# A change to a kernel

A Trainium2 kernel in raw Bass for eight cores. Each change is traced through the code before it is run; then its result is given, and at the end why.

## The inputs

From the reference program:

~~~python
D_MODEL = 1024
BATCH = 8
SEQ = 4096
DEPTH = 1
CHUNK = 64
SUB = 16
N_SUB = CHUNK // SUB
HG_DK = 128
HG_HEADS = D_MODEL // HG_DK
HG_DV = D_MODEL // HG_HEADS
HG_WIDTH = HG_HEADS * HG_DK
HG_VWIDTH = HG_HEADS * HG_DV
CONV_WIDTH = D_MODEL
CONV_TAPS = 31
FFN_HIDDEN = -(-8 * D_MODEL // (3 * 256)) * 256
DEEPNORM_ALPHA = (2 * DEPTH) ** 0.25
DEEPNORM_BETA = (8 * DEPTH) ** -0.25
LN_EPS = 1e-5
IN_WIDTH = 2 * HG_WIDTH + 2 * HG_VWIDTH + 2 * CONV_WIDTH + 2 * D_MODEL
IN_SPLITS = [HG_WIDTH,
             2 * HG_WIDTH,
             2 * HG_WIDTH + HG_VWIDTH,
             2 * HG_WIDTH + 2 * HG_VWIDTH,
             2 * HG_WIDTH + 2 * HG_VWIDTH + CONV_WIDTH,
             2 * HG_WIDTH + 2 * HG_VWIDTH + 2 * CONV_WIDTH,
             2 * HG_WIDTH + 2 * HG_VWIDTH + 2 * CONV_WIDTH + D_MODEL]
kernel_name = "hgrn2_conformer_conv_gated_hybrid"
def setup_inputs(seed: int = 0) -> dict:
    key = jax.random.key(seed)
    ks = jax.random.split(key, 20)
    f32 = jnp.float32
    def nrm(k, shape, scale):
        return jax.random.normal(k, shape, f32) * scale
    return {
        "x": jax.random.normal(ks[0], (BATCH, SEQ, D_MODEL), f32),
        "w_in": nrm(ks[1], (DEPTH, D_MODEL, IN_WIDTH), D_MODEL ** -0.5),
        "lb_param": nrm(ks[2], (DEPTH + 1, HG_WIDTH), 0.1),
        "hg_norm_g": 1.0 + nrm(ks[3], (DEPTH, HG_DV), 0.01),
        "w_hg_out": nrm(ks[4], (DEPTH, HG_VWIDTH, D_MODEL), HG_VWIDTH ** -0.5),
        "conv_w": nrm(ks[5], (DEPTH, CONV_TAPS, CONV_WIDTH), CONV_TAPS ** -0.5),
        "conv_b": nrm(ks[6], (DEPTH, CONV_WIDTH), 0.01),
        "conv_ln_g": 1.0 + nrm(ks[7], (DEPTH, CONV_WIDTH), 0.01),
        "conv_ln_b": nrm(ks[8], (DEPTH, CONV_WIDTH), 0.01),
        "w_conv_out": nrm(ks[9], (DEPTH, CONV_WIDTH, D_MODEL), CONV_WIDTH ** -0.5),
        "w_out": nrm(ks[10], (DEPTH, D_MODEL, D_MODEL), D_MODEL ** -0.5 * DEEPNORM_BETA),
        "ln1_g": 1.0 + nrm(ks[11], (DEPTH, D_MODEL), 0.01),
        "ln1_b": nrm(ks[12], (DEPTH, D_MODEL), 0.01),
        "w_ffn_in": nrm(ks[13], (DEPTH, D_MODEL, 2 * FFN_HIDDEN), D_MODEL ** -0.5),
        "w_ffn_out": nrm(ks[14], (DEPTH, FFN_HIDDEN, D_MODEL), FFN_HIDDEN ** -0.5 * DEEPNORM_BETA),
        "ln2_g": 1.0 + nrm(ks[15], (DEPTH, D_MODEL), 0.01),
        "ln2_b": nrm(ks[16], (DEPTH, D_MODEL), 0.01),
    }
~~~

## The kernel

This version passes the check below. Parts that the changes do not touch are left out, as marked.

~~~python
import itertools
import numpy as np
from contextlib import ExitStack
import concourse.bass as bass
import concourse.mybir as mybir
from concourse.bass_utils import run_bass_kernel_spmd
F32 = mybir.dt.float32
BF16 = mybir.dt.bfloat16
AF = mybir.ActivationFunctionType
ALU = mybir.AluOpType
D = 1024
NH = 8
FFN = 2816
NFF = FFN // 128
TAPS = 31
ALPHA = 2.0 ** 0.25
LN_EPS = 1e-5
RMS_EPS = LN_EPS * 128.0
N_CORES = 8
SEQ = 4096
TS = 512
TW = 158
CG = 16
UW = 33
PAGE = 128
XLAT = 0.1
OVERLAP = {"act": 0.09, "dve": 0.085, "pool": 0.05}
DMA_LAT = {"sp": 2.4, "pool": 4.4}
DMA_SHARE = {"sp": 0.37, "pool": 0.63}
STATS = False
CBIAS = 0
CLEAD = 4
TAILM = 4
MA = 0
TAILN = 1
TBIAS = 0
NW1 = 12
NWARM = 40
NW2 = 27
NCAST = 23
PP_N = 48
CST_N = 132
TAB_N = 128 * 1266
class Queues:
    def __init__(self):
        self.now = 0.0
        self.left = {"sp": [], "pool": []}
    @staticmethod
    def rates(left):
        both = bool(left["sp"]) and bool(left["pool"])
        return {q: (DMA_SHARE[q] if both else 1.0) for q in left if left[q]}
    def run(self, left, now, until):
        while True:
            r = self.rates(left)
            if not r:
                return max(now, until)
            q = min(r, key=lambda k: left[k][0] / r[k])
            step = left[q][0] / r[q]
            if now + step > until:
# ... lines 60 to 66 left out
    def issue(self, q, t, work):
        if t > self.now:
            self.now = self.run(self.left, self.now, t)
        self.left[q].append(work)
        left = {k: list(v) for k, v in self.left.items()}
        now = self.now
        while left[q]:
            r = self.rates(left)
            step = min(left[k][0] / r[k] for k in r)
            now = self.run(left, now, now + step + 1e-9)
        return now + DMA_LAT[q]
class Prog:
    ENGS = ("pe", "act", "dve", "pool", "sp")
    SAME_SYNC = ("act", "dve", "pool")
    TBL_US = 2.5
    PRIO_US = 0.01
    def __init__(self):
        self.ops = []
        self.lastw = {}
        self.readers = {}
        self.dsem_count = {}
        self.epoch = 0
        self.bias = 0
    def add(self, eng, fn, reads=(), writes=(), dsem=None, dur=0.3, lat=0.0, tbl=None, prio=0, nb=0, alts=None):
        i = len(self.ops)
        deps = set()
        for r in reads:
            w = self.lastw.get(r)
            if w is not None:
                deps.add(w)
        for w_ in writes:
            lw = self.lastw.get(w_)
            if lw is not None:
                deps.add(lw)
            deps.update(self.readers.get(w_, ()))
        deps.discard(i)
        for r in reads:
            self.readers.setdefault(r, {})[i] = None
        for w_ in writes:
            self.lastw[w_] = i
            self.readers[w_] = {}
        op = dict(eng=eng, fn=fn, deps=deps, dsem=dsem, sig=False, dval=None, ep=self.epoch,
                  dur=dur, lat=lat, tbl=tbl, prio=i + prio + self.bias, nb=nb, alts=alts)
        if dsem is not None:
            self.dsem_count[dsem] = self.dsem_count.get(dsem, 0) + 16
            op["dval"] = self.dsem_count[dsem]
        self.ops.append(op)
        return i
    def list_schedule(self):
        ops = self.ops
        n = len(ops)
        body = [i for i in range(n) if ops[i]["fn"] is not None]
        tailops = [i for i in range(n) if ops[i]["fn"] is None]
        succ = [[] for _ in range(n)]
        indeg = [0] * n
        last_d = {}
        for i in body:
            ds = set(ops[i]["deps"])
            k = ops[i]["dsem"]
            if k is not None:
                if k in last_d:
                    ds.add(last_d[k])
# ... lines 129 to 137 left out
        def make_ready(i):
            for e_ in (ops[i]["alts"] or (ops[i]["eng"],)):
                ready[e_].append(i)
# ... lines 141 to 146 left out
        while left:
            best = None
            for e in self.ENGS:
                lst = ready[e]
                if not lst:
                    continue
                t_e = max(eng_free[e], min(ready_t[i] for i in lst))
# ... lines 154 to 157 left out
            if e == "act":
                i = min(lst, key=lambda q: (max(t_e, ready_t[q]) + self.PRIO_US * ops[q]["prio"] +
                                            (self.TBL_US if ops[q]["tbl"] not in (None, tbl_cur) else 0.0)))
                t_e = max(t_e, ready_t[i])
            else:
                i = min((q for q in lst if ready_t[q] <= t_e + 1e-9), key=lambda q: ops[q]["prio"])
            op = ops[i]
            if op["alts"]:
                for e_ in op["alts"]:
                    ready[e_].remove(i)
                op["fn"], op["dur"] = op["alts"][e]
                op["eng"], op["alts"] = e, None
            else:
                lst.remove(i)
            dur = op["dur"]
            if e == "act" and op["tbl"] is not None and op["tbl"] != tbl_cur:
                dur += 1.3
                tbl_cur = op["tbl"]
            eng_free[e] = t_e + dur - (0.0 if op["dsem"] else OVERLAP.get(e, 0.0))
            fin = t_e + dur
            if op["dsem"]:
                fin = queues.issue(e, t_e, op["nb"])
            makespan = max(makespan, fin)
            op["t"], op["fin"] = t_e, fin
            order.append(i)
            left -= 1
            for j in succ[i]:
                indeg[j] -= 1
                lat = (0.03 if e != "pe" else 0.0) if ops[j]["eng"] == e and op["dsem"] is None else XLAT
                if fin + lat > ready_t[j]:
                    ready_t[j] = fin + lat
# ... lines 189 to 197 left out
    def finalize(self):
        ops = self.ops
        for op in ops:
            keep = set()
            for d in op["deps"]:
                dop = ops[d]
                if dop["dsem"] is not None:
                    keep.add(d)
                elif dop["eng"] != op["eng"] or op["eng"] in self.SAME_SYNC:
# ... lines 207 to 210 left out
        for op in ops:
            if op["dsem"] is None and op["sig"]:
                k = (op["eng"], op["ep"])
                cnt[k] = cnt.get(k, 0) + 1
# ... lines 215 to 217 left out
        for op in ops:
            need = {}
            for d in op["deps"]:
                dop = ops[d]
                if dop["dsem"] is not None:
                    key, val = ("d", dop["dsem"]), dop["dval"]
                else:
                    key, val = ("e", (dop["eng"], dop["ep"])), dop["sval"]
# ... lines 226 to 233 left out
            op["waits"] = waits
    def emit(self, block, esems, dsems):
        handles = {"pe": block.tensor, "act": block.scalar, "dve": block.vector,
                   "pool": block.gpsimd, "sp": block.sync}
        for ename in self.ENGS:
            myops = [op for op in self.ops if op["eng"] == ename]
            if not myops:
                continue
            def body(eng, myops=myops, ename=ename):
                for op in myops:
                    for (kind, k), val in op["waits"]:
                        eng.wait_ge(dsems[k] if kind == "d" else esems[k], val)
                    if op["fn"] is None:
                        continue
                    inst = op["fn"](eng)
                    if op["dsem"] is not None:
                        inst.then_inc(dsems[op["dsem"]], 16)
                    elif op["sig"]:
                        inst.then_inc(esems[(ename, op["ep"])], 1)
            handles[ename](body)
class Sbuf:
    def __init__(self, nc):
        self.nc = nc
        self.base = (nc.sbuf_base + PAGE - 1) // PAGE * PAGE
        self.end = 229368
        self.names = {}
        self.n = 0
    def at(self, name, off, shape, dt):
        sz = 4 if dt == F32 else 2
        nb = sz
        for d in shape[1:]:
            nb *= d
        assert self.base + off + nb <= self.end, (name, self.base + off + nb - self.end)
        self.n += 1
        nm = f"sb_{name}_{self.n}"
        h = self.nc.alloc_sbuf_tensor_at(nm, shape, dt, offset=self.base + off)
        self.names[h[:].tensor.name] = off
        return h
def build_nc(S):
    NST = S // TS
    NBLK = S // 128
    nc = bass.Bass("TRN2", target_bir_lowering=False)
    def din(name, shape):
        return nc.dram_tensor(name, shape, F32, kind="ExternalInput").ap()
# ... lines 278 to 287 left out
    out_d = nc.dram_tensor("out", [S, D], F32, kind="ExternalOutput").ap()
    w2b_d = nc.dram_tensor("w2b", [NW2, 128, 4096], BF16).ap()
    tabb_t = nc.dram_tensor("tabb", [128, TAB_N // 128], BF16)
    tabb_d = tabb_t.ap()
    tabb_h = tabb_d.tensor
    ons_d = nc.dram_tensor("ons", [NST, 128, 8, TS], BF16).ap()
    ys_d = nc.dram_tensor("ys", [D, S], F32).ap()
    ys_h = ys_d.tensor
    P = Prog()
    A = Sbuf(nc)
    es = ExitStack()
    with es:
        pos = [0]
        def take(nbytes):
            o = pos[0]
            pos[0] += (nbytes + PAGE - 1) // PAGE * PAGE
            return o
        cst = A.at("cst", take(CST_N * 4), [128, CST_N], F32)
        pp = A.at("pp", take(PP_N * 4), [128, PP_N], F32)
        identB = A.at("identB", take(256), [128, 128], BF16)
        ones128 = A.at("ones128", take(256), [128, 128], BF16)
        ones1024 = A.at("ones1024", take(256), [128, 128], BF16)
# ... lines 310 to 327 left out
        to = take(2 * 5120)
# ... lines 329 to 336 left out
        F = [A.at(f"F{i}", take(4096), [128, 2, TS], F32) for i in range(4)]
# ... lines 338 to 347 left out
        U = [A.at(f"U{p}", take(1536), [128, 6, 128], BF16) for p in range(2)]
# ... lines 349 to 353 left out
        def sub(start, end):
            c = [start]
            def f(name, shape, dt):
                nb = 4 if dt == F32 else 2
                for d in shape[1:]:
                    nb *= d
                h = A.at(name, c[0], shape, dt)
                c[0] += (nb + PAGE - 1) // PAGE * PAGE
                assert c[0] <= end, (name, c[0] - end)
                return h
            return f
# ... lines 365 to 370 left out
        R0 = inR("R0", [128, 4, D], F32)
        hT = inR("hT", [128, 8, TS], BF16)
        part = A.at("part", ro + 8192, [128, 8, TS], F32)
        on0 = A.at("on0", ro + 24576, [128, 8, TS], BF16)
# ... lines 375 to 389 left out
        pst = es.enter_context(nc.psum_tensor("pst", [128, 4096], F32))
        psname = {pst[:].tensor.name}
        NEP = 16
        esems = {(e, ep): es.enter_context(nc.semaphore(f"s_{e}_{ep}"))
                 for e in ("pe", "act", "dve", "pool") for ep in range(NEP)}
        dsems = {}
        def keys(ap):
            nm = ap.tensor.name
            dims = [list(d) for d in ap.ap]
            sz = 4 if ap.dtype == F32 else 2
            row = dims[0][0]
            col = ap.offset % row
            if nm in psname:
                last = col + sum(st_ * (n_ - 1) for st_, n_ in dims[1:])
                return [("ps", b) for b in range(col * sz // 2048, last * sz // 2048 + 1)]
            base = A.names[nm]
            dd = []
            for st_, n_ in dims[1:]:
# ... lines 408 to 424 left out
            return [("sb", q) for q in pg]
        def ks(*aps):
            r = []
            for a in aps:
                if a is not None and not isinstance(a, (int, float)):
                    r += keys(a)
            return r
        def fsz(ap):
            n = 1
            for d in ap.shape[1:]:
                n *= d
            return n
        def mmg(lst, er=(), rk=None, fast=True):
            rd, wr, dur = list(er), [], 0.0
            for (o, l, r, s0, s1) in lst:
                if rk is None:
                    rd += ks(l, r)
                wr += ks(o)
                n_ = fsz(r)
                dur += n_ / 2371.0 if n_ >= 128 else 0.0292
            if rk is not None:
                rd += rk
            def fn(e):
                for (o, l, r, s0, s1) in lst:
                    i = e.matmul(o, lhsT=l, rhs=r, start=s0, stop=s1)
                return i
            P.add("pe", fn, rd, set(wr), dur=dur)
        def trg(lst, ident):
            rd, wr = ks(ident), []
            for (o, i_) in lst:
                rd += ks(i_)
                wr += ks(o)
            def fn(e):
                for (o, i_) in lst:
                    i = e.transpose(o, i_, ident)
                return i
            P.add("pe", fn, rd, set(wr), dur=0.056 * len(lst))
        TB = {AF.Tanh: "A", AF.Silu: "A", AF.Ln: "B", AF.Exp: "B", AF.Sigmoid: "C"}
        def act(out, in_, func, scale=None, bias=None, er=(), ew=(), wkeys=None, prio=0):
            kw = {}
            np_ = 0
            if scale is not None:
                kw["scale"] = scale
                np_ += not isinstance(scale, float)
            if bias is not None:
                kw["bias"] = bias
                np_ += not isinstance(bias, float)
            P.add("act", lambda e: e.activation(out=out, in_=in_, func=func, **kw),
                  ks(in_, scale, bias) + list(er), (ks(out) if wkeys is None else wkeys) + list(ew),
                  dur=0.17 + fsz(out) / 1200.0 + 0.1 * np_, tbl=TB.get(func), prio=prio)
        def fast(*aps):
            return all(a.tensor.name not in psname for a in aps)
        def tt_(out, in0, in1, op, eng="dve", wkeys=None):
            d = 0.17 + fsz(out) / 960.0 if eng == "dve" else 0.2 + fsz(out) / 474.0
            P.add(eng, lambda e: e.tensor_tensor(out=out, in0=in0, in1=in1, op=op), ks(in0, in1),
                  ks(out) if wkeys is None else wkeys, dur=d)
        def ts_(out, in0, s1, s2, op0, op1, eng="dve"):
            d = 0.17 + fsz(out) / (1700.0 if fast(in0, out) else 960.0)
            P.add(eng, lambda e: e.tensor_scalar(out=out, in0=in0, scalar1=s1, scalar2=s2, op0=op0, op1=op1),
                  ks(in0, s1, s2), ks(out), dur=d)
        def stt(out, in0, scalar, in1, op0, op1, wkeys=None, er=()):
            P.add("dve", lambda e: e.scalar_tensor_tensor(out=out, in0=in0, scalar=scalar, in1=in1,
                                                          op0=op0, op1=op1), ks(in0, in1, scalar) + list(er),
                  ks(out) if wkeys is None else wkeys, dur=0.17 + fsz(out) / 960.0)
        def cp_any(out, in_, scale=None):
            kw = {} if scale is None else {"scale": scale}
            if scale is None:
                fv = lambda e: e.tensor_copy(out=out, in_=in_)
            else:
                fv = lambda e: e.tensor_scalar(out=out, in0=in_, scalar1=scale, scalar2=None, op0=ALU.mult, op1=ALU.bypass)
            P.add("act", fv, ks(in_), ks(out),
                  alts={"act": (lambda e: e.activation(out=out, in_=in_, func=AF.Copy, **kw), 0.17 + fsz(out) / 1200.0),
                        "dve": (fv, 0.17 + fsz(out) / 960.0)})
        def shifted(out, in_, bias):
            fa = lambda e: e.activation(out=out, in_=in_, func=AF.Identity, bias=bias)
            P.add("act", fa, ks(in_, bias), ks(out), alts={
                "act": (fa, 0.27 + fsz(out) / 1200.0),
                "dve": (lambda e: e.tensor_scalar(out=out, in0=in_, scalar1=bias, scalar2=None, op0=ALU.add, op1=ALU.bypass),
                        0.17 + fsz(out) / 1700.0)})
        def cp(out, in_, eng="dve"):
            if eng == "act":
                P.add("act", lambda e: e.activation(out=out, in_=in_, func=AF.Copy), ks(in_), ks(out),
                      dur=0.17 + fsz(out) / 1200.0)
            else:
                P.add(eng, lambda e: e.tensor_copy(out=out, in_=in_), ks(in_), ks(out),
                      dur=0.17 + fsz(out) / (1920.0 if eng == "dve" and fast(in_, out) else 960.0))
        def memset(ap, v, eng="pool"):
            P.add(eng, lambda e: e.memset(ap, v), [], ks(ap), dur=0.3 + fsz(ap) / 960.0)
        def dma(eng, out, in_, sem, rd=(), wr=(), nbytes=None, prio=0):
            if sem not in dsems:
                dsems[sem] = es.enter_context(nc.semaphore("d_" + sem))
            r_, w_ = list(rd), list(wr)
            if in_.tensor.name in A.names:
                r_ += ks(in_)
            if out.tensor.name in A.names:
                w_ += ks(out)
            P.add(eng, lambda e: e.dma_start(out=out, in_=in_), r_, w_, dsem=sem,
                  dur=0.45 if eng == "sp" else 0.6, prio=prio, nb=nbytes)
        free = {"h": [0, 2, 4], "c": [6, 7]}
        def newps(pool):
            i = free[pool].pop(0)
            return pst[:, i * 512:(i + (2 if pool == "h" else 1)) * 512]
        def relps(pool, *hs):
            for h in hs:
                free[pool].append(keys(h)[0][1])
        cnt = {}
        def rot(name, lst):
            i = cnt.get(name, 0)
            cnt[name] = i + 1
            return lst[i % len(lst)]
        def xload(t, k, n=4, gate=None):
            w = 8 // n
            dma("pool", xT[:, t, k * w:(k + 1) * w, :], xt_d[t, :, k * w:(k + 1) * w, :], f"x{(t % 2) * 4 + k}",
                rd=[] if gate is None else [gate], nbytes=w * 0.89)
        SLOT1 = {0: 0, 1: 1, 8: 4, 2: 2, 9: 3, 3: 4, 4: 0, 10: 1, 5: 3, 6: 2, 11: 4, 7: 1}
        def w1chunk(b, k, gate=None):
            i = SLOT1[b]
            dma("pool", slots[i][:, 2 * k:2 * k + 2, :].rearrange("p a b -> p (a b)"), w1_d[b, :, k * 1024:(k + 1) * 1024],
                f"w{i}{k}", rd=[] if gate is None else [gate], nbytes=2.9)
        ssem = ([f"v{i}" for i in range(7)] + [f"o{i}_{j}" for i in range(2) for j in range(4)] + ["R0", "R1"] +
                [f"t{i}" for i in range(14)])
        def stage(items, n):
            w = 8 // n
            for k in range(n):
                for dst, src, a, eng in items:
                    st = stg[a][:, k * w:(k + 1) * w, :].rearrange("p a b -> p (a b)")
                    dma("sp", st, src[:, k * w * 512:(k + 1) * w * 512], ssem.pop(0), nbytes=1.03 if w == 1 else w * 0.65)
                    out = dst[:, k * w:(k + 1) * w, :].rearrange("p a b -> p (a b)")
                    cp(out, st, eng)
        memset(ones128[:], 1.0 / 128.0, eng="dve")
        warm = pst[:, 3584:3712]
        mmg([(warm, ones128[:], ones128[:], True, True) for _ in range(NWARM)])
        for kc in range(8):
            dma("sp", stg01[:, kc, :], xw_d[:, kc, :], ssem.pop(0), nbytes=1.4)
            cp(slots[SLOT1[8]][:, kc, :], stg01[:, kc, 512:1024])
            cp(xT[:, 0, kc, :], stg01[:, kc, 0:512], "act")
        dma("sp", cst[:], cst_d, "c0", nbytes=2.75)
        dma("sp", pp[:], pp_d, "c1", nbytes=1.0)
        stage([(slots[SLOT1[0]], w1_d[0], 2, "dve")], 4)
        stage([(slots[SLOT1[1]], w1_d[1], 3, "dve")], 4)
# ... lines 565 to 571 left out
        for i in range(2):
            P.add("dve", lambda e, i=i: e.memset(ub[i][:, :, 0:1, :], 0.0), [],
                  [("u", i, "z")] + (ks(stg[3][:]) if i else []), dur=0.9)
        P.bias = 200
        tt_(lbt[:, 3, :], lbp[:, 0, :], lbp[:, 1, :], ALU.subtract)
# ... lines 577 to 580 left out
        P.bias = 0
        glu_done = [0]
        first = []
        def quad(a):
            return a.rearrange("p (a b) -> p a b", b=4)
        def glu_unit(q, blk):
            if blk == 0 and q > 0:
                w1_flush(8 + q)
            W = slots[SLOT1[8 + q]]
            par = q % 2
            if q == 0 and blk < 4:
                if blk == 0:
                    first.extend([newps("c"), newps("c"), newps("h")])
                    first[2:] = [first[2][:, 0:512], first[2][:, 512:1024]]
                    for kc in range(8):
                        mmg([(first[b], xT[:, 0, kc, b * 128:b * 128 + 128], W[:, kc, :],
                              kc == 0, kc == 7) for b in range(4)])
                ps = first[blk]
                sg = rot("sg", sg1)
                act(sg[:], ps[:, 256:512], AF.Tanh, scale=0.5)
                stt(ub[par][:, :, 1 + blk, :], quad(sg[:]), 1.0, quad(ps[:, 0:256]), ALU.add, ALU.mult, wkeys=[("u", par, blk)])
                if blk < 2:
                    relps("c", ps)
                if blk == 3:
                    relps("h", first[2])
                glu_done[0] = blk + 1
                return
            ps = newps("c")
            mmg([(ps, xT[:, blk // 4, kc, blk % 4 * 128:blk % 4 * 128 + 128], W[:, kc, :], kc == 0, kc == 7) for kc in range(8)])
            sg = rot("sg", sg1)
            act(sg[:], ps[:, 256:512], AF.Tanh, scale=0.5)
            stt(ub[par][:, :, 1 + blk, :], quad(sg[:]), 1.0, quad(ps[:, 0:256]), ALU.add, ALU.mult, wkeys=[("u", par, blk)],
                er=[("u", par, "z")])
            relps("c", ps)
            glu_done[0] = q * NBLK + blk + 1
        def conv_load(q, g):
            G = q * CG + g
            T = Tt[G % 2]
            src = bass.AP(tabb_h, G * CG * TW, [[1, 128], [1, CG * TW]])
            dma("sp", T[:], src, f"T{G % 2}", rd=["tabb"] + ([("u", 0, 20)] if G < 2 else []), nbytes=3.6)
        def conv_unit(q, g):
            G = q * CG + g
            T = Tt[G % 2]
            u = ub[q % 2]
            ps = newps("c")
            lst = []
            for gr in range(4):
                for tail in range(2):
                    for j in range(4):
# ... lines 630 to 633 left out
                        rh = T[:, ti + 128:ti + 158] if tail else T[:, ti:ti + 128]
                        lst.append((o, lh, rh, not tail, bool(tail)))
            mmg(lst, rk=ks(T[:], u[:, g * CG // 4:(g + 1) * CG // 4]) + [("u", q % 2, "z")] +
                [("u", q % 2, b) for b in range(NBLK)])
            P.ops[-1]["dur"] = 0.48
            ys = yst[G % 3]
            if NBLK < 32:
# ... lines 641 to 643 left out
            for r0, n in rows:
                cp_any(ys[r0:r0 + n, :, ::-1], ps[r0:r0 + n].rearrange("p (a b) -> p a b", a=4), scale=0.5)
            for jj, (r0, n) in enumerate(rows):
                dst = bass.AP(ys_h, (G * CG + jj) * S, [[128, n], [4 * S, 4], [1, 128]])
                dma("sp", dst, ys[r0:r0 + n], f"y{G % 3}_{jj}", wr=[("ys", G, jj)], nbytes=1.0)
            relps("c", ps)
            if g + 2 < CG:
                conv_load(q, g + 2)
        def c_thread():
            for q in range(5):
# ... lines 654 to 656 left out
                for k in range(NBLK if q < 4 else CG):
# ... lines 658 to 663 left out
                    yield
        c8 = lambda a: a.rearrange("p (c t) -> p c t", t=64)
        flat = lambda a: a.rearrange("p a t -> p (a t)")
        def rms(s):
            p, t = divmod(s, NST)
            pM = newps("h")
            mmg([(pM[:, h * 512:(h + 1) * 512], ones128[:], osq[:, h, :], True, True) for h in range(2)])
            act(flat(rs1[:]), pM, AF.Ln, bias=c_eps_rms, er=[("ln", s + 1)], ew=[("rms", s)])
            relps("h", pM)
            act(flat(rs1[:]), flat(rs1[:]), AF.Exp, scale=-0.5)
            o_ = onst
            tt_(flat(o_[:]), flat(ot[:]), flat(rs1[:]), ALU.mult, wkeys=ks(o_[:]) + [("step", s)])
            dma("sp", ons_d[t, :, 2 * p:2 * p + 2, :], o_[:], f"os{t}", wr=[("ons", t, p)], nbytes=1.6)
        def pair(s):
            p, t = divmod(s, NST)
# ... lines 679 to 685 left out
            def proj(W, c0):
                ps = newps("h")
                for h in range(2):
                    mmg([(ps[:, h * 512:(h + 1) * 512], W[:, kc, c0 + h * 128:c0 + (h + 1) * 128], xT[:, t, kc, :],
                          kc == 0, kc == 7) for kc in range(8)])
                return ps
            if s == 0:
                pf, pq = newps("h"), newps("h")
                for kq in range(4):
                    mmg([(ps[:, h * 512:(h + 1) * 512], Wqf[:, kc, c0 + h * 128:c0 + (h + 1) * 128], xT[:, t, kc, :],
                          kc == 0, kc == 7) for ps, c0 in ((pf, 256), (pq, 0)) for h in range(2)
                         for kc in (2 * kq, 2 * kq + 1)])
            if live:
                ps = pf if s == 0 else proj(Wqf, 256)
                act(flat(F1[:]), ps, AF.Tanh, scale=0.5)
                relps("h", ps)
                yield
            if live:
                ps = pq if s == 0 else proj(Wqf, 0)
                act(flat(F0[:]), ps, AF.Silu)
                relps("h", ps)
                yield
            if s >= 1:
                pT = newps("h")
                pv = pT[:, 0:512].bitcast(BF16)
                Kf = [K3[:, h].rearrange("p c s t -> p (c s t)") for h in range(2)]
                trg([(pv[:, (h * 4 + b) * 128:(h * 4 + b + 1) * 128], Kf[h][:, b * 256:b * 256 + 128])
                     for h in range(2) for b in range(4)], identB[:])
                cp_any(ktm[:].rearrange("p h a b -> p (h a b)"), pv)
                relps("h", pT)
                pA = newps("h")
                mmg([(pA[:, h * 512 + b * 128 + hf * 64:h * 512 + b * 128 + hf * 64 + 64],
                      Kf[h][:, b * 256 + hf * 64:b * 256 + hf * 64 + 128],
                      Qp[:, h, b * 128 + hf * 64:b * 128 + hf * 64 + 64], True, True)
                     for h in range(2) for b in range(4) for hf in range(2)])
                tt_(Am[:].rearrange("p h a b -> p (h a) b"), pA.rearrange("p (a b) -> p a b", a=8),
                    mask.unsqueeze(1).broadcast_to([128, 8, 128]), ALU.mult)
                relps("h", pA)
                yield
            if live:
                if s == 0:
                    ps = newps("h")
                    for kq in range(4):
                        mmg([(ps[:, h * 512:(h + 1) * 512], Woi[:, kc, h * 128:(h + 1) * 128], xT[:, t, kc, :],
                              kc == 0, kc == 7) for h in range(2) for kc in (2 * kq, 2 * kq + 1)])
                else:
                    ps = proj(Woi, 0)
                act(flat(og[s % 2][:]), ps, AF.Silu, ew=[("so", s)])
                relps("h", ps)
                yield
            if s >= 1:
                pK = newps("h")
                mmg([(pK[:, h * 512 + b * 128:h * 512 + (b + 1) * 128], ktm[:, h, b, :],
                      vp[:, b, h * 128:(h + 1) * 128], True, True) for h in range(2) for b in range(4)])
                for b in range(4):
                    for h in range(2):
                        g = tp * 4 + b
                        stt(U[h][:, g % 6, :], U[h][:, (g - 1) % 6, :], rp[:, h, 2 * b:2 * b + 1],
                            pK[:, h * 512 + b * 128:h * 512 + (b + 1) * 128], ALU.mult, ALU.add)
                relps("h", pK)
                yield
            if s >= 1:
                pO = newps("h")
                lst = []
                for h in range(2):
# ... lines 751 to 757 left out
                stt(flat(ot[:]), pO, gn, flat(ogp[:]), ALU.mult, ALU.mult, er=[("sq", s)])
                relps("h", pO)
                yield
            if not live:
                rms(s - 1)
                return
            v = vt
            ps = newps("h")
            for tb in range(4):
                mmg([(ps[:, tb * 256:(tb + 1) * 256], xT[:, t, kc, tb * 128:(tb + 1) * 128], Woi[:, kc, 256:512],
                      kc == 0, kc == 7) for kc in range(8)])
            cp_any(v[:].rearrange("p a b -> p (a b)"), ps)
            relps("h", ps)
            yield
            for h in range(2):
                H = 2 * p + h
                act(F2[:, h, :], F1[:, h, :], AF.Ln, scale=lbt[:, 1, H:H + 1], bias=lbt[:, 3, H:H + 1],
                    er=[("so", s)], ew=[("ln", s)], prio=-40)
                f2r = F2[:, h, ::-1]
                P.add("dve", lambda e, f2r=f2r: e.tensor_tensor_scan(out=f2r, data0=smask[:], data1=f2r, initial=0.0,
                                                                     op0=ALU.mult, op1=ALU.add),
                      ks(F2[:, h, :], smask[:]), ks(F2[:, h, :]), dur=0.15 + 2 * TS / 960.0, prio=-80)
            yield
            for h in range(2):
# ... lines 782 to 805 left out
        NSTEP = 4 * NST
# ... lines 807 to 809 left out
        def w1_next(force=False):
            b, k = w1q[0]
            p_, q_ = w1free[b]
            ok = step_no[0] >= p_ * NST and glu_done[0] >= q_ * NBLK
            assert ok or not force, b
            if ok:
                w1q.pop(0)
                w1chunk(b, k, ((("so", "ln")[k % 2], step_no[0] - 1) if step_no[0] > 1 else ("u", 0, 8)))
            return ok
        def w1_flush(b):
            while any(x[0] == b for x in w1q):
                w1_next(True)
        NUNIT = 4 * NBLK + CG
        CEND = NSTEP - CLEAD
        ct = c_thread()
        done = [0]
        def c_units(n):
            while done[0] < min(n, NUNIT):
                d = done[0]
                if 8 <= d < NBLK - 4 and d % 2 == 0:
                    xload(d // 4 + 1, d % 4 // 2, 2, ("u", 0, d - 4))
                P.bias = CBIAS if d > 3 else 0
                next(ct)
                P.bias = 0
                done[0] += 1
        c_units(4)
        dma("pool", identB[:], id_d, "c3", rd=[("u", 0, 3)], nbytes=2.7)
        free["a"] = [6, 7, 0, 1, 2, 3, 4, 5]
        w2seq = [0, 4] * 4 + [0, 4, 2, 1] * 2 + [5, 6, 2, 1, 0, 4] * 64
        def group(b):
            return range(0, 9) if b < 9 else range(9, NCAST) if b < NCAST else range(NCAST, NW2)
        def w2load(b, KC=8):
            i = w2seq.pop(0)
            dma("sp", slots[i][:, 0:KC, :].rearrange("p a b -> p (a b)"), w2b_d[b, :, 0:KC * 512], f"v{i}",
                rd=[("w2b", k, q) for k in group(b) for q in range(2)], nbytes=3.0 * KC / 8)
            return slots[i]
        def cast(b, k, gate):
            dma("pool", w2b_d[b, :, k * 2048:(k + 1) * 2048], w2_d[b, :, k * 2048:(k + 1) * 2048], f"cw{group(b)[0]}",
                rd=[gate], wr=[("w2b", b, k)], nbytes=3.4)
        def loads(i):
            if i > 0:
                dma("pool", xT2[:], xt_d[i], "xT2", nbytes=5.2)
            dma("sp", (on2 if i else on0)[:], ons_d[i], "on2", rd=[("ons", i, p) for p in range(4)], nbytes=3.8)
        def load_cpre(i, qs=range(4)):
            for q in qs:
                src = bass.AP(ys_h, 2 * q * 128 * S + i * TS, [[S, 128], [128 * S, 2], [1, TS]])
                dma("sp", cpre[:, 2 * q:2 * q + 2, :], src, f"cp{q}",
                    rd=[("ys", G, jj) for G in range(q * CG, (q + 1) * CG) for jj in range(4)], nbytes=1.6)
        def load_R(i):
            src = x_d[i * TS:(i + 1) * TS, :].rearrange("(tb p) d -> p tb d", p=128)
            dma("sp", Rb[i % 2][:], src, f"R{i % 2}", rd=[("out", i - 1)], nbytes=7.2)
        def conv_ln(i):
            sc = scr2 if i else scr2[:4]
            pool = "a" if i else "c"
            if i < 2:
                if i:
                    pS1, pS2 = newps(pool), newps(pool)
                for j in range(8):
                    xb, sq = (hT[:, 2 * j % 8, :], hT[:, 2 * j % 8 + 1, :]) if i else (un[:, j, :], mixed[:, j, :])
                    shifted(xb, cpre[:, j, :], cb[:, j:j + 1])
                    act(sq, cpre[:, j, :], AF.Square, bias=cb[:, j:j + 1])
# ... lines 871 to 873 left out
                if i == 0:
                    pS1, pS2 = newps(pool), newps(pool)
                    mmg([(ps, ones1024[:], src[:, j, :], j == 0, j == 7) for ps, src in ((pS1, un), (pS2, mixed))
                         for j in range(8)])
            else:
# ... lines 879 to 890 left out
                cp(b2[:], S2[:])
                pS1, pS2 = newps(pool), newps(pool)
                mmg([(pS1, ones1024[:], b1[:], True, True)])
                mmg([(pS2, ones1024[:], b2[:], True, True)])
# ... lines 895 to 897 left out
            tt_(var[:], pS2, m2[:], ALU.subtract)
            relps(pool, pS1, pS2)
            lv = rot("scr2", sc)
            act(lv[:], var[:], AF.Ln, bias=c_eps_ln)
# ... lines 902 to 909 left out
        def merge(i, pool="a", cs=(1, 0)):
            for j in range(8):
                W = w2load(j)
                g_ = []
                for c in cs:
                    src = (xT2, on2, un) if i else (xT[:, 0], on0, un)
                    ps, py = newps(pool), newps(pool)
                    mmg([(ps, W[:, kc, c * 128:(c + 1) * 128], src[0][:, kc, :], kc == 0, kc == 7) for kc in range(8)])
                    mmg([(py, W[:, kc, (c + 2) * 128:(c + 3) * 128], src[c + 1][:, kc, :], kc == 0, kc == 7) for kc in range(8)])
                    sa = part[:, j, :] if cs == (0,) else rot("scr2", scr2 if i else scr2[:4])[:]
                    act(sa, ps, AF.Tanh, scale=0.5)
                    stt(sa, sa, 1.0, py, ALU.add, ALU.mult)
                    relps(pool, ps, py)
                    g_.append(sa)
                if cs == (1,):
# ... lines 925 to 927 left out
                yield
        def layer_norm(R, tb, gi, eps, pool=False, halves=None):
            st_ = stt_[tb]
            rk = R[:, tb, :]
            for q in range(2):
                P.add("dve", lambda e, q=q: e.bn_stats(out=st_[:, q * 6:q * 6 + 6], in_=R[:, tb, q * 512:(q + 1) * 512]),
                      ks(R[:, tb, q * 512:(q + 1) * 512]), ks(st_[:, 0:12]), dur=0.7)
            P.add("dve", lambda e: e.bn_aggr(out=st_[:, 12:14], in_=st_[:, 0:12]), ks(st_[:]), ks(st_[:]), dur=0.2)
            mean, rstd, nb = st_[:, 12:13], st_[:, 15:16], st_[:, 16:17]
            ts_(st_[:, 14:15], st_[:, 13:14], eps, None, ALU.add, ALU.bypass)
            P.add("pool", lambda e: e.tensor_tensor(out=rstd, in0=st_[:, 14:15], in1=cst[:, 131:132], op=ALU.pow),
                  ks(st_[:], cst[:]), ks(st_[:]), dur=0.5)
            if pool:
                P.add("pool", lambda e: e.tensor_scalar(out=nb, in0=mean, scalar1=rstd, scalar2=-1.0,
                                                        op0=ALU.mult, op1=ALU.mult), ks(st_[:]), ks(st_[:]), dur=0.4)
                act(rk, rk, AF.Identity, scale=rstd, bias=nb)
                tt_(rk, rk, lnt[:, gi, :], ALU.mult, eng="pool")
                tt_(rk, rk, lnt[:, gi + 1, :], ALU.add, eng="pool")
            elif halves:
                for h in range(2):
                    c = slice(h * 512, (h + 1) * 512)
                    stt(R[:, tb, c], R[:, tb, c], mean, lnt[:, gi, c], ALU.subtract, ALU.mult)
                    stt(R[:, tb, c], R[:, tb, c], rstd, lnt[:, gi + 1, c], ALU.mult, ALU.add)
                    halves(c)
            else:
                stt(rk, rk, mean, lnt[:, gi, :], ALU.subtract, ALU.mult)
                stt(rk, rk, rstd, lnt[:, gi + 1, :], ALU.mult, ALU.add)
        def outproj(i):
            R = Rb[i % 2]
            Ws = [w2load(8), w2load(9)]
            for tb in range(4):
                for nb in range(2):
                    ps = newps("a")
                    mmg([(ps, mixed[:, kc, tb * 128:(tb + 1) * 128], Ws[nb][:, kc, :], kc == 0, kc == 7)
                         for kc in range(8)])
                    r = R[:, tb, nb * 512:(nb + 1) * 512]
                    stt(r, r, 2.0 * ALPHA, ps, ALU.mult, ALU.add, wkeys=ks(r) + [("out", i)])
                    relps("a", ps)
                layer_norm(R, tb, 0, 4.0 * LN_EPS)
                yield
        def h_trans(i):
            R = Rb[i % 2]
            for tb in range(4):
                b = rot("hb", hb)
                cp(b[:], R[:, tb, :], eng="act")
                ps = newps("a")
                pv = ps.bitcast(BF16)
                trg([(pv[:, kc * 128:(kc + 1) * 128], b[:, kc * 128:(kc + 1) * 128]) for kc in range(8)], identB[:])
                cp_any(hT[:, :, tb * 128:(tb + 1) * 128], pv[:, 0:1024].rearrange("p (a b) -> p a b", a=8))
                relps("a", ps)
                yield
        def ffn1(i):
            for jj in range(NFF):
                if jj % 2 == 0:
                    W = w2load(10 + jj // 2)
                split = jj < 2 and i in (0, NST - 1)
                if jj == 0 and split:
                    first[:] = [newps("a") for _ in range(4)]
                    for t0 in (0, TS // 2):
                        for ps, c in zip(first, (0, 256, 128, 384)):
                            mmg([(ps[:, t0:t0 + TS // 2], W[:, kc, c:c + 128], hT[:, kc, t0:t0 + TS // 2], kc == 0, kc == 7)
                                 for kc in range(8)])
                if split:
                    pg, pu = first[2 * jj:2 * jj + 2]
                else:
                    pg, pu = newps("a"), newps("a")
                    jc = (jj % 2) * 128
                    for ps, c in ((pg, jc), (pu, 256 + jc)):
                        mmg([(ps, W[:, kc, c:c + 128], hT[:, kc, :], kc == 0, kc == 7) for kc in range(8)])
                sg = rot("scr2", scr2)
                act(sg[:], pg, AF.Silu)
                tt_(actb[:, jj, :], sg[:], pu, ALU.mult, wkeys=ks(actb[:, jj, :]) + [("f", i, jj)])
                if i == 0 and jj < 2 * (NW2 - NCAST):
                    cast(NCAST + jj // 2, jj % 2, ("f", 0, jj))
                relps("a", pg, pu)
                yield
        def ffn2(i):
            R = Rb[i % 2]
            Ws, last = {}, i == NST - 1
            for tb, nb in sorted(itertools.product(range(4), range(2)), key=lambda q: q if last else q[::-1]):
                if nb not in Ws:
                    Ws[nb] = [w2load(21 + nb * 3 + g, 8 if g < 2 else 6) for g in range(3)]
                ps = newps("a")
                for k0, k1 in ((0, 16), (16, NFF)):
                    mmg([(ps, actb[:, kc, tb * 128:(tb + 1) * 128], Ws[nb][kc // 8][:, kc % 8, :], kc == 0, kc == NFF - 1)
                         for kc in range(k0, k1)])
                r = R[:, tb, nb * 512:(nb + 1) * 512]
                stt(r, r, ALPHA, ps, ALU.mult, ALU.add)
                relps("a", ps)
                if nb == 1:
                    def store(c, n=1.2):
                        dma("sp", out_d[i * TS + tb * 128:i * TS + (tb + 1) * 128, c], R[:, tb, c], f"o{i % 2}_{tb}",
                            nbytes=n)
                    if last and tb == 3:
                        layer_norm(R, tb, 2, LN_EPS, halves=store)
                    else:
                        layer_norm(R, tb, 2, LN_EPS, True)
                        store(slice(0, D), 2.8)
                yield
        def run(*gens):
            gens = list(gens)
            while gens:
                for g in list(gens):
                    try:
                        next(g)
                    except StopIteration:
                        gens.remove(g)
        def tail_a():
            loads(0)
            yield from merge(0, "c", (0,))
        def tail_b():
            load_cpre(0, range(3))
            while done[0] < NUNIT:
                yield
            load_cpre(0, (3,))
            yield from conv_ln(0)
            load_cpre(1)
            yield
        ta, tl, ended = tail_a(), tail_b(), []
        def steps_of(gen, n):
            P.bias = TBIAS
            for _ in range(n):
                if gen not in ended and next(gen, "end") == "end":
                    ended.append(gen)
            P.bias = 0
            return gen in ended
        for s in range(NSTEP + 1):
# ... lines 1055 to 1075 left out
            if s == 1:
                dma("pool", tabb_d, tab_d, "tb", rd=[("u", 0, 10)], wr=["tabb"], nbytes=2.7)
            b0, b1 = [max(0, min(NCAST, ((k - 2) * NCAST) // (NSTEP * 3 // 4 - 2))) for k in (s, s + 1)]
            for b in range(b0, b1):
# ... lines 1080 to 1082 left out
        P.epoch = 7
# ... lines 1084 to 1086 left out
        P.epoch = 8
        load_R(0)
        dma("sp", lnt[:].rearrange("p a b -> p (a b)"), lnp_d, "c2", nbytes=9.0)
        loads(1)
        run(conv_ln(1))
        load_cpre(2)
        run(outproj(0))
        load_R(1)
        m1, ht = merge(1), h_trans(0)
        for k in range(4):
            next(m1)
        run(m1, ht)
        loads(2)
        run(ffn1(0), conv_ln(2))
        for i in range(1, NST):
            P.epoch = 8 + i
            if i + 2 < NST:
                load_cpre(i + 2)
            f2, ht = ffn2(i - 1), h_trans(i)
            for k in range(4):
                next(f2)
            run(outproj(i))
            for k in range(4):
                next(f2)
                if k:
                    next(ht)
            run(f2, ht)
            if i + 1 < NST:
                load_R(i + 1)
# ... lines 1116 to 1121 left out
        run(ffn2(NST - 1))
        P.add("sp", None)
        fin = P.ops[-1]
        P.list_schedule()
        print("list schedule: estimated makespan %.0f us, %d ops" % (P.est_makespan, len(P.ops)))
        if STATS:
            for ep in range(NEP):
                o = [x for x in P.ops if x["ep"] == ep and x["fn"] is not None]
                if o:
                    t0 = min(x["t"] for x in o)
                    t1 = max(x["t"] + x["dur"] for x in o)
                    seq = [x["tbl"] for x in P.ops if x["eng"] == "act" and x["ep"] == ep and x["tbl"]]
                    print(ep, "%.0f %.0f" % (t0, t1), {e: round(sum(x["dur"] for x in o if x["eng"] == e)) for e in P.ENGS},
                          "tables", sum(a != b for a, b in zip(seq, seq[1:])))
        P.finalize()
        print("largest semaphore value", P.max_sval, "dma sems", len(dsems), "sbuf end", fend)
        fin["waits"] = [(("d", k), v) for k, v in P.dsem_count.items() if k[0] == "o" and k[1] not in "ns"]
        block = es.enter_context(nc.Block())
        P.emit(block, esems, dsems)
    return nc
def make_consts():
    c = np.zeros((128, CST_N), np.float32)
    p = np.arange(128)[:, None]
    t = np.arange(128)[None, :]
    c[:, 0:128] = (p >= t).astype(np.float32)
    c[:, 128] = RMS_EPS
    c[:, 129] = LN_EPS
    c[:, 130] = 4.0 * LN_EPS
    c[:, 131] = -0.5
    return c
def pack_params(lb_param, hg_norm_g, conv_b, conv_ln_g, conv_ln_b):
    pp = np.zeros((128, PP_N), np.float32)
    pp[:, 0:16] = lb_param.reshape(2, NH, 128).transpose(2, 0, 1).reshape(128, 16)
    pp[:, 16] = hg_norm_g.reshape(128)
    pp[:, 20:28] = conv_b.reshape(8, 128).T
    pp[:, 28:36] = conv_ln_g.reshape(8, 128).T
    pp[:, 36:44] = conv_ln_b.reshape(8, 128).T
    return pp
def pack_weights(w_in, w_hg, w_cv, w_out, w_f1, w_f2):
    def blk(cols):
        b = np.concatenate(cols, axis=1)
        kc = b.shape[0] // 128
        o = np.zeros((128, 8, 512), np.float32)
        o[:, 0:kc, :] = b.reshape(kc, 128, 512).transpose(1, 0, 2)
        return o.reshape(128, 4096)
    def sl(w, a, n):
        return w[:, a:a + n]
# ... lines 1169 to 1175 left out
    for j in range(8):
        w2.append(blk([sl(w_in, 6144 + j * 128, 128), sl(w_in, 7168 + j * 128, 128), sl(w_hg, j * 128, 128),
                       sl(w_cv, j * 128, 128)]))
    for nb in range(2):
        w2.append(blk([sl(w_out, nb * 512, 512)]))
    for j in range(11):
        w2.append(blk([sl(w_f1, j * 256, 256), sl(w_f1, FFN + j * 256, 256)]))
    for nb in range(2):
        for g in range(3):
            w2.append(blk([w_f2[g * 1024:min(FFN, (g + 1) * 1024), nb * 512:(nb + 1) * 512]]))
    return np.stack(w1), np.stack(w2)
def pack_taps(conv_w):
    tab = np.zeros(TAB_N, np.float32)
    base = np.arange(D) * TW + 127
    for d in range(TAPS):
        tab[base + d] = conv_w[TAPS - 1 - d]
    return tab.reshape(128, TAB_N // 128)
def make_in_maps(x, w_in, lb_param, hg_norm_g, w_hg_out, conv_w, conv_b, conv_ln_g, conv_ln_b,
                 w_conv_out, w_out, ln1_g, ln1_b, w_ffn_in, w_ffn_out, ln2_g, ln2_b):
    f = lambda a: np.ascontiguousarray(np.asarray(a, dtype=np.float32))
    pp = pack_params(f(lb_param), f(hg_norm_g)[0], f(conv_b)[0], f(conv_ln_g)[0], f(conv_ln_b)[0])
    lnp = np.ascontiguousarray(np.broadcast_to(
# ... lines 1198 to 1205 left out
def block_reversed(a):
    return np.ascontiguousarray(a.reshape(-1, a.shape[-2] // 128, 128, D)[:, :, ::-1]).reshape(a.shape)
def post(out):
    return block_reversed(np.asarray(out, dtype=np.float32))
def build_for_sim(inp, S):
    return build_nc(S), make_in_maps(**inp)[0]
def kernel(**inputs):
    in_maps = make_in_maps(**inputs)
    nc = build_nc(SEQ)
    res = run_bass_kernel_spmd(nc, in_maps, core_ids=list(range(N_CORES)))
    return post(np.stack([np.asarray(r["out"], dtype=np.float32) for r in res.results], axis=0))
~~~

## The check

Each version is built for the chip and then run in the instruction-level simulator with its race detector on. The run must end, and the outputs must be finite and agree with the reference within bounds. A version can fail by a data race, a semaphore race, a deadlock, NaN or inf, wrong values, a read of memory that it has not written, or a refusal by the build. The simulator fills memory that was never written with NaN and refuses most reads of bytes that still belong to an earlier tile.

## Change 1, to the kernel above

~~~diff
--- before.py
+++ after.py
@@ -970,11 +970,12 @@
             for tb in range(4):
                 b = rot("hb", hb)
                 cp(b[:], R[:, tb, :], eng="act")
-                ps = newps("a")
-                pv = ps.bitcast(BF16)
-                trg([(pv[:, kc * 128:(kc + 1) * 128], b[:, kc * 128:(kc + 1) * 128]) for kc in range(8)], identB[:])
-                cp_any(hT[:, :, tb * 128:(tb + 1) * 128], pv[:, 0:1024].rearrange("p (a b) -> p a b", a=8))
-                relps("a", ps)
+                out, in_ = hT[:, :, tb * 128:(tb + 1) * 128], b[:]
+                nm = f"ht{tb}"
+                if nm not in dsems:
+                    dsems[nm] = es.enter_context(nc.semaphore("d_" + nm))
+                P.add("sp", lambda e, out=out, in_=in_: e.dma_start_transpose(out=out, in_=in_), ks(in_), ks(out), dsem=nm,
+                      dur=0.45, nb=2.0)
                 yield
         def ffn1(i):
             for jj in range(NFF):
~~~

### Trace

1. The diff has one hunk, in `h_trans`, inside `for tb in range(4)`.
 - Removed: `newps("a")` and its bf16 view, eight PE transposes through `identB`, the `cp_any` evacuation and `relps("a", ps)`. One PSUM bank per trip is no longer taken.
 - Added: `out, in_`, a semaphore `ht{tb}` made once, and one `P.add("sp", ...)` issuing `dma_start_transpose` from `b[:]` to `hT[:, :, tb*128:(tb+1)*128]`, with read keys, write keys, `dsem=nm`, `dur=0.45`, `nb=2.0`.

2. Operand legality. The Trainium skill's DMA page asks of a crossbar transpose: HWDGE issue, SBUF destination, 2-byte dtype, partitions in multiples of 16, 32-byte alignment. The issuer is SP. `hT` is `[128, 8, TS]` declared through `inR`, whose definition is left out; the earlier code copied a bf16 PSUM view into it and it feeds bf16 matmuls beside `w2load` slots. The source is 128 partitions by 1024. `hb` is declared in left-out lines; the old PE transpose wrote a bf16 view from it, which fits bf16. Slice starts for tb = 0, 1, 2, 3 are 0, 256, 512, 768 bytes in a 1024-byte row, all multiples of 32. These requirements are met, given bf16.

3. Is the layout the same? The old route placed `b[tok, kc*128+p]` at `hT[p, kc, tb*128+tok]`. The transpose of `[128, 1024]` has 1024 rows, while the output is `[128, 8, 128]`: 131072 elements on either side. Reading row r as kc = r // 128, p = r % 128 gives the same placement. A builder could take 2-D outputs only, or split rows as p*8+kc. The printed lines do not show its convention, and the Trainium skill does not say. This remains open, as a refusal or wrong values.

4. Source ordering. `cp(b[:], R[:, tb, :], eng="act")` writes `ks(b[:])`; the new op reads `ks(in_)`, so `add` puts the ACT op into its deps. Producer and consumer engines differ, so `finalize` keeps that dep by `dop["eng"] != op["eng"]`. When `rot("hb", hb)` comes back to a buffer, the ACT copy finds the DMA in `self.readers`, and `if dop["dsem"] is not None: keep.add(d)` makes it wait on the full completion value. Overwriting `b` during the read is therefore closed off.

5. Destination ordering. `ffn1` reads `hT[:, kc, :]` or half of it through `mmg`, with `rd += ks(l, r)`. The last writers of those pages are now the DMAs, so PE waits on `ht0`..`ht3` as needed. Before writing, the DMA takes the previous readers of the pages (PE matmuls of the preceding `ffn1`) and the last writer. For i = 0 the earlier users include `conv_ln(1)`, which uses `hT[:, 2 * j % 8, :]` as scratch; its writes there pass through `shifted` and `act` keys. Some of `keys` is left out, but the output slice is the one `cp_any` used before. Slices 256 bytes wide cover whole 128-byte pages if the base is page aligned.

6. Semaphore values. Each `ht{tb}` gets one DMA per i: 16 at i = 0, 64 at i = 3, 128 at i = 7. Could two DMAs on one semaphore be in flight? The i = 1 DMA for tb writes the pages that the i = 0 DMA wrote; either that DMA is the last writer and is waited for, or a later writer or reader is, after its own wait. The PE readers wait for 16 before the DMA for 32 issues. No increment can substitute for another. `last_d` also adds an edge for the schedule. Names `ht*` collide with none of the printed names.

7. Does the final wait miss anything? `fin["waits"]` selects keys starting with `o`; the `ht` DMAs are consumed by `ffn1`, upstream of the output stores, so they have finished.

8. Crossbar exclusivity. Two transposing streams corrupt each other. All transposes here come from one stream, SP; pool issues plain or casting copies only, and no remote DMA is printed. The hazard does not arise.

9. Removed block. The bank was taken and released within the same trip, so `free["a"]` stays balanced; later banks change identity, but dependencies follow `keys`. `identB` remains in use in `pair`. SP stalls on ACT follow one global list order whose edges point forward, so no wait cycle forms. Semaphores grow by four: 64 engine ones plus 75 DMA ones, of the 256 on the core, of which some are reserved.

10. Weighing: ordering, semaphores and alignment close by printed lines. The riskiest access is the 3-D output of the 1024-column transpose. Its dependencies close through `ks(in_), ks(out), dsem=nm`; its shape convention is open, with refusal first and wrong values second. The natural blocked reading gives exactly the old values, so a pass is the forecast, with moderate confidence.

Verdict before the run: it passes the check (chance of passing: 64 in 100).

### Result

The version passed the check.

## Why change 1 passed

A near version failed with a semaphore race:

~~~text
SemaphoreRace: SP (I-24733) increments semaphore 234:d_ht from 16 to 32 and is not ordered after Activation (I-17440)'s wait for it >= 16, which can be met by SP (I-24722) (incremented it to 16) and also by this update: on hardware the wait may pass after either.
~~~

From that version to this one:

~~~diff
--- before.py
+++ after.py
@@ -972,5 +972,5 @@
                 cp(b[:], R[:, tb, :], eng="act")
                 out, in_ = hT[:, :, tb * 128:(tb + 1) * 128], b[:]
-                nm = "ht"
+                nm = f"ht{tb}"
                 if nm not in dsems:
                     dsems[nm] = es.enter_context(nc.semaphore("d_" + nm))
~~~

The easiest break was the completion semaphore. `h_trans` issues four transposes, and no printed line makes one wait for the one just before it. A copy that reuses an `hb` buffer, `cp(b[:], R[:, tb, :], eng="act")`, has the earlier transpose among its readers, so ACT waits on that transpose's count.

In the near version all four used `nm = "ht"`. The message shows the effect: I-24722 raises `d_ht` to 16, I-24733 raises it to 32, and I-17440's wait for 16 on Activation can be met by either. That wait is likely the buffer reuse; the message does not name the line. The Trainium skill's DMA page states the hazard: when two DMAs in flight share a semaphore, one's engine increments can fill the count that a wait expects of the other.

`nm = f"ht{tb}"` gives each `tb` its own count. The next increment of `ht0` comes at i = 1. That DMA rewrites `hT` pages, so through `self.readers` it waits for the `ffn1(0)` matmuls. Those from jj = 2 on read `hT[:, kc, :]` whole, and so need all four i = 0 transposes and the ACT copies before them. Waits of i = 0 on PE, and on ACT within those copies, thus precede the second increment. The length of `hb` is left out.

The trace in hindsight. The forecast was right. Step 6 decided it: it asked whether two DMAs on one semaphore could be in flight and used the per-`tb` names. The near run's waiter was Activation, and its wait is likely the one that step 4 had found but treated as buffer protection only.



The counts of 16, 64 and 128 at i = 0, 3 and 7 agree with NST = 8. The pass settles step 3's open doubt in the checker: the 3-D output is accepted and its placement agrees with the reference. Step 3 had left the builder's layout open, and step 10's forecast rested on a guess about it. Step 2 assumed bf16 for `hb`, whose definition is left out; steps 5 and 9 leaned partly on `keys` and `list_schedule`. A chip run is not run.

To carry over. When an engine copy becomes a loop of DMAs, check every wait on their semaphore, including the one that protects reuse of the source buffer. Where a wait counts one DMA and not another that can be in flight beside it, the other needs its own semaphore, or an order that puts its increment after that wait or after the increments that the wait counted.
